# A change to a kernel

A Trainium2 kernel in raw Bass. Each change is traced through the code before it is run; then its result is given, and at the end why.

## The inputs

From the reference program:

~~~python
D_MODEL = 1024
BATCH = 1
SEQ = 256
DEPTH = 2
CONV_WIDTH = D_MODEL // 2
CONV_K = 3
N_HEADS = 8
QK_NOPE_DIM = 64
QK_ROPE_DIM = 32
V_HEAD_DIM = 64
QK_HEAD_DIM = QK_NOPE_DIM + QK_ROPE_DIM
Q_LORA_RANK = 256
KV_LORA_RANK = 128
ROPE_THETA = 10000.0
Q_BLOCK = 128
N_BRANCHES = 2
IN_COLS = 3 * CONV_WIDTH + Q_LORA_RANK + KV_LORA_RANK + QK_ROPE_DIM + N_BRANCHES * D_MODEL
N_EXPERTS = 16
N_GROUPS = 4
EXPERTS_PER_GROUP = N_EXPERTS // N_GROUPS
TOP_K = 2
D_EXPERT = 256
D_SHARED = 256
EPS = 1e-6
kernel_name = "hybrid_conv_mla_grouped_moe_adaln_encoder"
_drawn_inputs = setup_inputs
def setup_inputs(seed: int = 0) -> dict:
    key = jax.random.key(seed)
    ks = jax.random.split(key, 32)
    f32 = jnp.float32
    def nrm(k, shape, fan_in, mult=1.0):
        return jax.random.normal(k, shape, f32) * (mult * fan_in ** -0.5)
    def gain(k, shape):
        return 1.0 + 0.02 * jax.random.normal(k, shape, f32)
    x = jax.random.normal(ks[0], (BATCH, SEQ, D_MODEL), f32)
    c = jax.random.normal(ks[1], (BATCH, D_MODEL), f32)
    offset = jax.random.randint(ks[2], (BATCH, 1), 0, SEQ, dtype=jnp.int32)
    positions = jnp.broadcast_to(jnp.arange(SEQ, dtype=jnp.int32)[None, :], (BATCH, SEQ)) + offset
    L = DEPTH
    return {
        'x': x,
        'c': c,
        'positions': positions,
        'w_ada': nrm(ks[3], (L, D_MODEL, 6 * D_MODEL), D_MODEL, 0.5),
        'b_ada': 0.01 * jax.random.normal(ks[4], (L, 6 * D_MODEL), f32),
        'g_mix': gain(ks[5], (L, D_MODEL)),
        'g_ffn': gain(ks[6], (L, D_MODEL)),
        'w_in': nrm(ks[7], (L, D_MODEL, IN_COLS), D_MODEL),
        'conv_w': nrm(ks[8], (L, CONV_K, CONV_WIDTH), CONV_K),
        'g_q_a': gain(ks[9], (L, Q_LORA_RANK)),
        'w_uq': nrm(ks[10], (L, Q_LORA_RANK, N_HEADS * QK_HEAD_DIM), Q_LORA_RANK),
        'g_kv_a': gain(ks[11], (L, KV_LORA_RANK)),
        'w_ukv': nrm(ks[12], (L, KV_LORA_RANK, N_HEADS * (QK_NOPE_DIM + V_HEAD_DIM)), KV_LORA_RANK),
        'g_qn': gain(ks[13], (L, QK_HEAD_DIM)),
        'g_kn': gain(ks[14], (L, QK_HEAD_DIM)),
        'w_conv_out': nrm(ks[15], (L, CONV_WIDTH, D_MODEL), CONV_WIDTH),
        'w_attn_out': nrm(ks[16], (L, N_HEADS * V_HEAD_DIM, D_MODEL), N_HEADS * V_HEAD_DIM),
        'w_o': nrm(ks[17], (L, D_MODEL, D_MODEL), D_MODEL),
        'w_router': nrm(ks[18], (D_MODEL, N_EXPERTS), D_MODEL),
        'b_router': 0.01 * jax.random.normal(ks[19], (N_EXPERTS,), f32),
        'w_e_gate': nrm(ks[20], (L, N_EXPERTS, D_MODEL, D_EXPERT), D_MODEL),
        'w_e_up': nrm(ks[21], (L, N_EXPERTS, D_MODEL, D_EXPERT), D_MODEL),
        'w_e_down': nrm(ks[22], (L, N_EXPERTS, D_EXPERT, D_MODEL), D_EXPERT),
        'w_s_gate': nrm(ks[23], (L, D_MODEL, D_SHARED), D_MODEL),
        'w_s_up': nrm(ks[24], (L, D_MODEL, D_SHARED), D_MODEL),
        'w_s_down': nrm(ks[25], (L, D_SHARED, D_MODEL), D_SHARED),
    }
def setup_inputs(seed=0):
    import zlib
    import numpy as np
    out = dict(_drawn_inputs(seed))
    spreads = {}
    factors = {'g_q_a': 8.0, 'g_kv_a': 5.121, 'g_qn': 8.0, 'g_kn': 8.0}
    for name, (base, spread) in spreads.items():
        noise = np.random.default_rng([zlib.crc32(name.encode()), seed]).standard_normal(out[name].shape)
        drawn = base * np.exp(spread * noise) if base else spread * noise
        out[name] = __import__('jax').numpy.asarray(drawn.astype(out[name].dtype))
    for name, factor in factors.items():
        out[name] = (out[name] * factor).astype(out[name].dtype)
    return out
~~~

## The kernel

This version passes the check below. Parts that the changes do not touch are left out, as marked.

~~~python
from contextlib import ExitStack
import numpy as np
import concourse.bass as bass
from concourse import mybir
from concourse.alu_op_type import AluOpType as ALU
ACT = mybir.ActivationFunctionType
AX = mybir.AxisListType
F32 = mybir.dt.float32
BF16 = mybir.dt.bfloat16
I32 = mybir.dt.int32
P = 128
EPS = 1e-6
ROPE_THETA = 10000.0
BANK = 512
SLOTS = 64
CHUNK = 4096
RING = 5
class Signal:
    def __init__(self, sem, per_layer=1):
        self.sem, self.per_layer = sem, per_layer
    def __call__(self, layer, n=1):
        return self.sem, layer * self.per_layer + n
def trunk(nc, x, c, positions, w_ada, b_ada, g_mix, g_ffn, w_in, conv_w, g_q_a, w_uq, g_kv_a, w_ukv,
          g_qn, g_kn, w_conv_out, w_attn_out, w_o, w_router, b_router, w_e_gate, w_e_up, w_e_down,
          w_s_gate, w_s_up, w_s_down, out):
    _, S, D = x.shape
    L = w_in.shape[0]
    CW = w_conv_out.shape[1]
    QR, KR = w_uq.shape[1], w_ukv.shape[1]
    E, F = w_e_gate.shape[1], w_e_gate.shape[3]
    DH = g_qn.shape[1]
    NH = w_uq.shape[2] // DH
# ... lines 33 to 39 left out
    C = D // P
    NB = CW // P
    LAT = QR + KR + RD
    QB = QR // P
    PAIRS = E // 2
    GROUPS = S // SLOTS
    EXTRAS = 8
    assert 2 * S // SLOTS <= EXTRAS
    ITERS = EXTRAS // 2
    SCALE = DH ** -0.5
    FC = F // P
    UNITS = 22
# ... lines 52 to 55 left out
    o_ga = o_lat + LAT
    o_gb = o_ga + D
    with ExitStack() as ctx:
# ... lines 59 to 62 left out
        ring = sb("ring", [P, RING, CHUNK])
# ... lines 64 to 106 left out
        extra_expert = sb("extra_expert", [P, EXTRAS], I32)
# ... lines 108 to 124 left out
        qk = part(5128, T, 2, NH, DH)
# ... lines 126 to 128 left out
        qkT = part(10760, 2, 2, S)
# ... lines 130 to 149 left out
        s_act = part(16896, FC, S)
        aT = part(17408, FC, P)
# ... lines 152 to 165 left out
        psum = ctx.enter_context(nc.psum_tensor("psum", [P, 8, BANK], F32))
        slot_loaded = [signal(f"slot{i}_loaded") for i in range(RING)]
# ... lines 168 to 186 left out
        mod_ready = signal("mod_columns_ready")
# ... lines 188 to 205 left out
        unit_psum = signal("unit_in_psum", UNITS)
# ... lines 207 to 212 left out
        gb_tanh = signal("gate_b_tanh", 4)
        qkT_psum = signal("qk_turned", NH)
        qkT_ready = signal("qkT_ready", NH)
# ... lines 216 to 247 left out
        gu_psum = signal("gate_up_in_psum", PAIRS)
        tanh_ready = signal("expert_tanh_ready", PAIRS)
        act_ready = signal("expert_act_ready", PAIRS)
        aT_psum = signal("expert_act_turned", PAIRS)
        aT_ready = signal("aT_ready", PAIRS)
        down_psum = signal("down_in_psum", 2 * PAIRS)
        y_act = signal("y_by_scalar", PAIRS)
        y_dve = signal("y_by_vector", PAIRS)
        added_psum = signal("added_to_tokens", PAIRS)
        moe_psum = signal("moe_out_in_psum")
        moe_added = signal("moe_added", 1)
        extras_ready = signal("extras_listed")
        x_loaded_w = signal("extra_weights_loaded")
# ... lines 261 to 275 left out
        x_free = signal("extra_pass_done")
        chunks, number = [], {}
        def chunk(key, pieces, freed_by):
            number[key] = len(chunks)
            chunks.append((pieces, freed_by))
        def ada_chunks(s):
            w = w_ada[s // 3, :, (s % 3) * 4 * BANK:(s % 3 + 1) * 4 * BANK].rearrange("(c p) n -> p c n", p=P)
            for i in range(4):
                chunk(("ada", s, i), [(0, 2, w[:, 2 * i:2 * i + 2, :])], ada_sums(0, 4 * s + i + 1))
        def in_chunk(l, key, a, n, freed_by):
# ... lines 286 to 293 stand in the diff
            in_chunk(l, "cb", o_cb, CW, unit_psum(l, 6))
            chunk(("conv", l), [(0, NB, w_conv_out[l].rearrange("(c p) n -> p c n", p=P))], unit_psum(l, 10))
            for i in range(2):
# ... lines 297 to 304 stand in the diff
                chunk((f"wo{i}", l), [(0, C, w_o[l, :, i * BANK:(i + 1) * BANK].rearrange("(c p) n -> p c n", p=P))],
                      mix_psum(l, 2 + 2 * i))
            if l + 1 < L:
# ... lines 308 to 320 stand in the diff
            n = number[key]
            return slot_loaded[n % RING].sem, 16 * len(pieces_before(n))
        def pieces_before(n):
            return [q for i in range(n % RING, n + 1, RING) for q in chunks[i][0]]
        PRM = {}
        at = 0
        for l in range(L):
            for name, n in (("g_mix", C), ("g_ffn", C), ("g_q_a", QB), ("g_kv_a", 1), ("conv", 3 * NB)):
                PRM[name, l] = at
                at += n
        PRM["c"] = at
        NROWS = at + C
# ... lines 333 to 335 left out
        sh_of = lambda l, which: mod_cols[:, l % 2, 0, 0:C] if which == 0 else mod_cols[:, l % 2, 1, C:2 * C]
        block = ctx.enter_context(nc.Block())
# ... lines 338 to 366 stand in the diff
                    dst = ring[:, n % RING, :].rearrange("p (k n) -> p k n", k=k)[:, :, a:a + width]
                    sp.dma_start(dst, src).then_inc(slot_loaded[n % RING].sem, 16)
                for l in range(L):
                    if n == number["cc", l]:
                        if l:
                            sp.wait_ge(*up_psum(l - 1, 2 * T))
                        sp.dma_start(uq_sb, w_uq[l].rearrange("(c p) n -> p c n", p=P)).then_inc(latw_loaded.sem, 16)
                        sp.dma_start(ukv_sb, w_ukv[l]).then_inc(latw_loaded.sem, 16)
                    if n == number["shared", l]:
                        if l:
# ... lines 377 to 384 stand in the diff
        @block.gpsimd
        def _(gp):
# ... lines 387 to 407 left out
            def gates(l, which):
                gp.wait_ge(*ada_row_ready(0, 3 * l + 2 + which))
                if l:
                    gp.wait_ge(*(mix_added if which == 0 else moe_added)(l - 1))
                first = 0 if which == 0 else 2
                for j in range(2):
                    q = 32 * (first + j)
                    ins = gp.partition_broadcast(gate_rows[:, which, j * BANK:(j + 1) * BANK], ada_row[q:q + 1, :], P)
                    if j == 0:
                        link(ins)
                ins.then_inc(gate_ready.sem, 1)
# ... lines 419 to 431 stand in the diff
        def _(act):
            for l in range(L):
# ... lines 434 to 450 left out
            def load_bias(s):
                if s >= 2:
                    act.wait_ge(*ada_row_ready(0, s - 1))
                for j in range(4):
                    a = ((s % 3) * 4 + j) * BANK
                    act.dma_start(ada_bias[32 * j:32 * j + 32, s % 2, :],
                                  b_ada[s // 3, a:a + BANK].partition_broadcast(32)) \
                        .then_inc(bias_loaded[s % 2].sem, 16)
            def mod_columns(s, bank):
                act.wait_ge(*ada_turned(0, s + 1))
                src = psum[:, bank, :].rearrange("p (b j r) -> p j b r", b=4, r=32)[:, :, :, 0]
                nc.scalar.activation(mod_cols[:, (s // 3) % 2, s % 3, :].rearrange("p (j b) -> p j b", b=4), src,
                                     ACT.Identity).then_inc(mod_ready.sem, 1)
                if s + 2 < 3 * L:
                    load_bias(s + 2)
            def square_x(l, which):
                if which:
                    act.wait_ge(*mix_added(l))
                elif l:
# ... lines 470 to 493 left out
            mod_columns(0, 7)
            for l in range(L):
# ... lines 496 to 503 stand in the diff
                                         accum_out=sumsq[:, t, 0:1])
                    nc.scalar.activation(unused[:, t, QR:], psum[:, 2 + t, QR:QR + KR], ACT.Square,
                                         accum_out=sumsq[:, t, 1:2]).then_inc(lat_squares.sem, 1)
                def copy_cc(j):
                    act.wait_ge(*unit_psum(l, 2 * j + 1))
# ... lines 509 to 518 left out
                for n, (t, what, bank) in enumerate(((0, "q", 2), (0, "kv", 4), (1, "q", 6), (1, "kv", 2))):
                    act.wait_ge(*up_psum(l, n + 1))
                    if what == "q":
                        flat = qk[:, t, 0].rearrange("p h d -> p (h d)")
                        nc.scalar.activation(flat[:, 0:BANK], psum[:, bank, :], ACT.Identity)
                        nc.scalar.activation(flat[:, BANK:], psum[:, bank + 1, 0:NH * DH - BANK], ACT.Identity) \
                            .then_inc(qkv_copied.sem, 1)
                    else:
                        src = psum[:, bank:bank + 2, :].rearrange("p b (h d) -> p (b h) d", d=ND + VD)
                        nc.scalar.activation(qk[:, t, 1, :, 0:ND], src[:, :, 0:ND], ACT.Identity)
                        nc.scalar.activation(v_sb[:, t, :, :], src[:, :, ND:], ACT.Identity) \
                            .then_inc(qkv_copied.sem, 1)
                def square_qk(t):
# ... lines 532 to 535 left out
                    nc.scalar.activation(sq[:, :, :], qk[:, t].rearrange("p a h d -> p (a h) d"), ACT.Square) \
                        .then_inc(qk_squares.sem, 1)
                def copy_ya(j):
                    act.wait_ge(*unit_psum(l, 7 + j))
                    nc.scalar.activation(merged[:, 2 * j:2 * j + 2, :].rearrange("p c s -> p (c s)"),
                                         psum[:, j % 2, :], ACT.Identity, scale=0.5).then_inc(ya_ready.sem, 1)
                def tanh_unit(n):
                    act.wait_ge(*unit_psum(l, n + 1))
# ... lines 544 to 549 left out
                    else:
                        j = n - 14
                        nc.scalar.activation(tanh_b[:, 2 * j:2 * j + 2, :].rearrange("p c s -> p (c s)"),
                                             psum[:, n % 2, :], ACT.Tanh, scale=0.5).then_inc(gb_tanh.sem, 1)
# ... lines 554 to 558 left out
                copy_ya(3)
                tanh_unit(10)
                def copy_qkT(h):
                    act.wait_ge(*qkT_psum(l, h + 1))
                    if h >= 2:
                        act.wait_ge(*scores_psum(l, h - 1))
                    nc.scalar.activation(qkT[0:DH, h % 2].rearrange("p a s -> p (a s)"), psum[0:DH, 2 + h % 2, :],
                                         ACT.Identity).then_inc(qkT_ready.sem, 1)
                copy_qkT(0)
                for h in range(NH):
                    if h + 1 < NH:
                        copy_qkT(h + 1)
                    act.wait_ge(*bias_ready(l, h + 1))
# ... lines 572 to 574 left out
                        ins = nc.scalar.activation(probs[:, h % 2, t, :], psum[:, 4 + h % 2, t * S:(t + 1) * S], ACT.Exp,
                                                   bias=bias_m[:, h % 2, t:t + 1], scale=SCALE,
                                                   accum_out=denom[:, h % 2, t:t + 1])
                    ins.then_inc(exp_done.sem, 1)
                    if h < 7:
                        tanh_unit(11 + h)
                    act.wait_ge(*pT_psum(l, h + 1))
                    if h >= 2:
# ... lines 583 to 591 stand in the diff
                    mod_columns(3 * l + 3, 7)
                act.wait_ge(*router_psum(l))
                nc.scalar.activation(router_out[0:E, :], psum[0:E, 5, 0:S], ACT.Identity).then_inc(router_copied.sem, 1)
# ... lines 595 to 600 left out
                for n in range(0, 2 * C, 2):
                    half, q = divmod(n, C)
# ... lines 603 to 610 left out
                def copy_y(i):
                    act.wait_ge(*down_psum(l, 2 * i + 1))
                    nc.scalar.activation(y[:, 0:BANK], psum[:, 7, :], ACT.Identity).then_inc(y_act.sem, 1)
                for i in range(PAIRS + 1):
                    if i < PAIRS:
                        act.wait_ge(*gu_psum(l, i + 1))
                        nc.scalar.activation(e_tanh[:, i % 2, :], psum[:, 4 + i % 2, 0:F], ACT.Tanh, scale=0.5) \
                            .then_inc(tanh_ready.sem, 1)
                    if i >= 1:
                        act.wait_ge(*aT_psum(l, i))
                        nc.scalar.activation(aT.rearrange("p c s -> p (c s)"), psum[:, 6, 0:FC * P], ACT.Identity) \
# ... lines 622 to 624 left out
                listed = act.value_load(n_extras[0:1, 0:1], min_val=0, max_val=EXTRAS)
                before = act.value_load(passes_before[0:1, 0:1], min_val=0, max_val=L * ITERS)
                with act.Fori(0, ITERS) as j:
                    with act.If(listed > 2 * j):
# ... lines 629 to 638 left out
                        nc.scalar.activation(e_tanh[:, 0, :], psum[:, 7, 0:F], ACT.Tanh, scale=0.5) \
                            .then_inc(x_tanh.sem, 1)
                        act.wait_ge(x_aT_psum.sem, j + before + 1)
                        nc.scalar.activation(aT.rearrange("p c s -> p (c s)"), psum[:, 6, 0:FC * P],
                                             ACT.Identity).then_inc(x_aT.sem, 1)
                        act.wait_ge(x_down.sem, j + before + 1)
                        nc.scalar.activation(y[:, 0:BANK], psum[:, 4, :], ACT.Identity).then_inc(x_y_act.sem, 1)
        @block.vector
        def _(ve):
# ... lines 648 to 675 left out
            turn = 1.5 * 2.0 ** 23
# ... lines 677 to 682 left out
            link(nc.vector.tensor_scalar(angle[:, 2], angle[:, 1], turn, None, ALU.add))
            link(nc.vector.tensor_scalar(angle[:, 1], angle[:, 2], -turn, None, ALU.add))
# ... lines 685 to 691 left out
            def mean_squares(l, n, outs):
                for k, (dst, src, width) in enumerate(outs):
                    ins = nc.vector.tensor_scalar(dst, src, 1.0 / width, EPS, ALU.mult, ALU.add)
# ... lines 695 to 702 left out
            def add_bias(s, bank):
                ve.wait_ge(*ada_sums(0, 4 * s + 4))
                ve.wait_ge(bias_loaded[s % 2].sem, 64 * (s // 2 + 1))
                if s:
                    ve.wait_ge(*ada_turned(0, s))
                    if s % 3 == 0:
                        ve.wait_ge(*gate_ready(s // 3 - 1, 2))
                    elif s % 3 == 2:
                        ve.wait_ge(*gate_ready(s // 3, 1))
                nc.vector.tensor_tensor(ada_row[:, :], psum[:, bank, :], ada_bias[:, s % 2, :], ALU.add) \
                    .then_inc(ada_row_ready.sem, 1)
            def gains(s):
                l, k = divmod(s, 3)
                ve.wait_ge(*mod_ready(0, s + 1))
# ... lines 717 to 730 left out
            norm_x(0, 0)
            add_bias(0, 7)
            gains(0)
# ... lines 734 to 740 stand in the diff
                for t in range(T):
                    nc.vector.tensor_scalar(lat_n[:, t, 0:QR], psum[:, 2 + t, 0:QR], rstd[:, t:t + 1], None, ALU.mult)
                    nc.vector.tensor_scalar(lat_n[:, t, QR:], psum[:, 2 + t, QR:QR + KR], rstd[:, T + t:T + t + 1],
                                            None, ALU.mult)
                    nc.vector.tensor_copy(qk[:, t, 1, :, ND:],
# ... lines 746 to 749 left out
                for j in range(2):
                    ve.wait_ge(*cc_ready(l, j + 1))
                    ve.wait_ge(*unit_psum(l, 2 * j + 2))
# ... lines 753 to 766 left out
                for j in range(2):
                    ve.wait_ge(*unit_psum(l, 5 + j))
                    nc.vector.tensor_tensor(yc[:, 2 * j:2 * j + 2, :], psum[:, j, :].rearrange("p (c s) -> p c s", c=2),
                                            yc[:, 2 * j:2 * j + 2, :], ALU.mult).then_inc(conv_ready.sem, 1)
                for t in range(T):
                    ve.wait_ge(*qk_squares(l, t + 1))
                    link(nc.vector.tensor_reduce(rstd[:, :], sq[:, :, :], AX.X, ALU.add))
                    mean_squares(l, 3 + t, [(mean_sq[:, :], rstd[:, :], DH)])
                    flat = qk[:, t].rearrange("p a h d -> p (a h) d")
                    link(nc.vector.tensor_tensor(flat, flat, rstd[:, :].unsqueeze(2).broadcast_to([P, 2 * NH, DH]),
                                                 ALU.mult))
                    for a in range(2):
                        ins = nc.vector.tensor_tensor(qk[:, t, a], qk[:, t, a],
                                                      head_gain[:, l, a, :].unsqueeze(1).broadcast_to([P, NH, DH]),
# ... lines 781 to 787 left out
                    for dst, a, b in ((tmp[0], x1, cos), (tmp[1], x2, sin), (tmp[2], x2, cos), (tmp[3], x1, sin)):
                        ins = nc.vector.tensor_tensor(dst, a, b, ALU.mult)
# ... lines 790 to 802 left out
                for h in range(NH):
# ... lines 804 to 811 left out
                        ins = nc.vector.tensor_scalar(probs[:, h % 2, t, :], probs[:, h % 2, t, :],
                                                      denom[:, h % 2, t:t + 1], None, ALU.mult)
# ... lines 814 to 824 stand in the diff
                    ve.wait_ge(*unit_psum(l, 19 + j))
                    ve.wait_ge(*gb_tanh(l, j + 1))
                    nc.vector.scalar_tensor_tensor(out=cc_tmp[:, j % 2, :],
# ... lines 828 to 834 left out
                def add_gated(which, sig, order, done):
                    ve.wait_ge(*gate_ready(l, which + 1))
                    for n, (t, half) in enumerate(order):
# ... lines 838 to 840 left out
                        xs = x_sb[:, t, half * BANK:(half + 1) * BANK]
                        link(nc.vector.tensor_tensor(tmp, psum[:, 2 * t + half, :],
                                                     gate_rows[:, which, half * BANK:(half + 1) * BANK], ALU.mult))
# ... lines 844 to 847 left out
                if l + 1 < L:
                    add_bias(3 * l + 3, 7)
                modulate_half(l, 1)
                if l + 1 < L:
# ... lines 852 to 911 left out
                for n in range(1, 2 * C, 2):
                    half, q = divmod(n, C)
# ... lines 914 to 921 left out
                def list_extras():
# ... lines 923 to 950 left out
                    nc.vector.tensor_copy(extra_expert[:, :], expert_f)
                    for src, dst in ((slot_of, slot_x), (combine, combine_x)):
                        for t in range(T):
# ... lines 954 to 956 left out
                            link(nc.vector.tensor_reduce(dst[:, t, :], scratch_e, AX.X, ALU.add))
# ... lines 958 to 967 left out
                for i in range(PAIRS + 1):
                    if i == 2:
                        list_extras()
                    if i < PAIRS:
                        ve.wait_ge(*tanh_ready(l, i + 1))
                        a = e_act[:, i % 2, :]
                        link(nc.vector.scalar_tensor_tensor(out=a, in0=e_tanh[:, i % 2, :], scalar=1.0,
                                                            in1=psum[:, 4 + i % 2, 0:F], op0=ALU.add, op1=ALU.mult))
                        nc.vector.scalar_tensor_tensor(out=a, in0=a, scalar=0.5, in1=psum[:, 4 + i % 2, F:2 * F],
                                                       op0=ALU.mult, op1=ALU.mult).then_inc(act_ready.sem, 1)
                    if i >= 1:
                        ve.wait_ge(*down_psum(l, 2 * i))
                        nc.vector.tensor_copy(y[:, BANK:], psum[:, 6, :]).then_inc(y_dve.sem, 1)
                ve.wait_ge(*extras_ready(l))
                listed = ve.value_load(n_extras[0:1, 0:1], min_val=0, max_val=EXTRAS)
                before = ve.value_load(passes_before[0:1, 0:1], min_val=0, max_val=L * ITERS)
                with ve.Fori(0, ITERS) as j:
                    with ve.If(listed > 2 * j):
                        for t in range(T):
                            for k in range(2):
                                ins = nc.vector.tensor_scalar(onehot_x[:, t, k, :], slot_id[:, :],
                                                              slot_x[:, t, bass.ds(2 * j + k, 1)], None, ALU.is_equal)
                        ins.then_inc(x_onehot.sem, 1)
                        ve.wait_ge(x_onehot.sem, j + before + 1)
                        for t in range(T):
                            for k in range(2):
                                ins = nc.vector.tensor_scalar(weighted_x[:, t, k, :], onehot_x[:, t, k, :],
                                                              combine_x[:, t, bass.ds(2 * j + k, 1)], None, ALU.mult)
# ... lines 996 to 1004 left out
                        nc.vector.scalar_tensor_tensor(out=e_act[:, 0, :], in0=e_tanh[:, 0, :], scalar=1.0,
                                                       in1=psum[:, 7, 0:F], op0=ALU.add, op1=ALU.mult) \
                            .then_inc(x_act1.sem, 1)
                        ve.wait_ge(x_act1.sem, j + before + 1)
                        nc.vector.scalar_tensor_tensor(out=e_act[:, 0, :], in0=e_act[:, 0, :], scalar=0.5,
                                                       in1=psum[:, 7, F:2 * F], op0=ALU.mult, op1=ALU.mult) \
                            .then_inc(x_act.sem, 1)
                        ve.wait_ge(x_down.sem, j + before + 1)
                        nc.vector.tensor_copy(y[:, BANK:], psum[:, 5, :]).then_inc(x_y_dve.sem, 1)
                ve.wait_ge(*moe_psum(l))
                add_gated(1, moe_psum, [(t, h) for t in range(T) for h in range(2)], moe_added)
        @block.tensor
# ... lines 1017 to 1024 stand in the diff
                        q = 2 * i + k
                        for j in range(4):
                            ins = nc.tensor.matmul(psum[32 * j:32 * j + 32, bank, :], c_act[:, q, :],
                                                   w[:, k, j * BANK:(j + 1) * BANK], start=q == 0, stop=q == C - 1)
                    ins.then_inc(ada_sums.sem, 1)
            def ada_turn(s, bank):
                pe.wait_ge(*ada_row_ready(0, s + 1))
                for b in range(4):
                    ins = turn(psum[:, bank, b * P:(b + 1) * P], ada_row[:, b * P:(b + 1) * P])
                ins.then_inc(ada_turned.sem, 1)
            def turn_x(l, which):
                pe.wait_ge(*xn_ready(l, which + 1))
                for b in range(4):
                    for k in range(2):
                        for t in range(T):
                            q = 2 * b + k
                            ins = turn(psum[:, 3 + b, k * S + t * P:k * S + (t + 1) * P], xn[:, t, q * P:(q + 1) * P])
                    ins.then_inc(xnT_ready.sem, 1)
            def unit(l, n, w, src, k, a):
# ... lines 1044 to 1050 left out
                ins.then_inc(unit_psum.sem, 1)
            def bank_emptied(l, n):
# ... lines 1053 to 1063 left out
                if p < 18:
                    return gb_tanh(l, p - 13)
                return yb_gated(l, p - 17)
            pe.wait_ge(*consts(0, 6))
            pe.wait_ge(params_loaded.sem, 16 * (7 * L + 3 + T))
            turn(psum[:, 6, 0:NROWS], rows[0:NROWS, :]).then_inc(cols_psum.sem, 1)
            pe.wait_ge(*c_ready(0))
# ... lines 1071 to 1082 stand in the diff
                w = slot(("lat", l), C)
                for t in range(T):
                    for q in range(C):
# ... lines 1086 to 1093 left out
                for t in range(T):
                    pe.wait_ge(*lat_ready(l, t + 1))
                    for b in range(QB + 1):
                        ins = turn(psum[:, 4 + t, b * P:(b + 1) * P], lat_n[:, t, b * P:(b + 1) * P])
# ... lines 1098 to 1100 left out
                def up_q(t, bank):
                    for a, n in ((0, BANK), (BANK, NH * DH - BANK)):
                        for q in range(QB):
                            ins = nc.tensor.matmul(psum[:, bank + a // BANK, 0:n], latT[:, q, t * P:(t + 1) * P],
                                                   uq_sb[:, q, a:a + n], start=q == 0, stop=q == QB - 1)
                    ins.then_inc(up_psum.sem, 1)
                def up_kv(t, bank):
                    for a in range(2):
                        ins = nc.tensor.matmul(psum[:, bank + a, :], latT[:, QB, t * P:(t + 1) * P],
                                               ukv_sb[:, a * BANK:(a + 1) * BANK], start=True, stop=True)
# ... lines 1111 to 1118 stand in the diff
                conv_unit(4, "cb", 0)
                pe.wait_ge(*qkv_copied(l, 1))
                up_kv(1, 2)
# ... lines 1122 to 1125 left out
                    unit(l, 6 + j, slot(("conv", l), NB), yc, NB, j * S)
                def gate_unit(n):
                    key = ("ga%d" if n < 14 else "gb%d") % ((n - 10) % 4 // 2)
                    pe.wait_ge(*loaded((key, l)))
                    unit(l, n, slot((key, l), C), hT, C, (n % 2) * S)
                def turn_qk(h):
                    if h >= 2:
                        pe.wait_ge(*qkT_ready(l, h - 1))
                    for a in range(2):
                        for t in range(T):
                            ins = turn(psum[0:DH, 2 + h % 2, a * S + t * P:a * S + (t + 1) * P], qk[:, t, a, h, :])
                    ins.then_inc(qkT_psum.sem, 1)
                def turn_probs(h):
                    pe.wait_ge(*probs_ready(l, h + 1))
                    if h:
                        pe.wait_ge(*pT_ready(l, h))
                    for k in range(T):
                        for t in range(T):
                            ins = turn(psum[:, 6, k * S + t * P:k * S + (t + 1) * P],
# ... lines 1145 to 1159 left out
                for h in range(NH):
                    if h + 1 < NH:
                        turn_qk(h + 1)
                    pe.wait_ge(*qkT_ready(l, h + 1))
                    if h >= 2:
                        pe.wait_ge(*exp_done(l, h - 1))
                    for t in range(T):
                        ins = nc.tensor.matmul(psum[:, 4 + h % 2, t * S:(t + 1) * S],
                                               qkT[0:DH, h % 2, 0, t * P:(t + 1) * P], qkT[0:DH, h % 2, 1, :],
                                               start=True, stop=True)
                    ins.then_inc(scores_psum.sem, 1)
# ... lines 1171 to 1196 stand in the diff
                    for t in range(T):
                        for q in range(C):
                            ins = nc.tensor.matmul(psum[:, 2 * t + half, :], merged[:, q, t * P:(t + 1) * P], w[:, q, :],
                                                   start=q == 0, stop=q == C - 1)
                        ins.then_inc(mix_psum.sem, 1)
                if l + 1 < L:
                    ada_products(3 * l + 3, 7)
                turn_x(l, 1)
                if l + 1 < L:
                    ada_turn(3 * l + 3, 7)
# ... lines 1207 to 1214 left out
                def shared_block(m, bank, sig=None):
                    for q in range(C):
                        ins = nc.tensor.matmul(psum[:, bank, (m % FC) * S:(m % FC + 1) * S], w[:, q, m * P:(m + 1) * P],
# ... lines 1218 to 1222 left out
                for t in range(T):
                    ins = turn(psum[:, 6, t * E:(t + 1) * E], router_out[0:E, t * P:(t + 1) * P])
# ... lines 1225 to 1228 left out
                if l + 1 < L:
                    pe.wait_ge(*mod_ready(0, 3 * l + 4))
# ... lines 1231 to 1239 left out
                for t in range(T):
                    for half in range(2):
                        for q in range(FC):
                            ins = nc.tensor.matmul(psum[:, 2 * t + half, :], s_act[:, q, t * P:(t + 1) * P],
                                                   sdown_sb[:, q, half * BANK:(half + 1) * BANK],
# ... lines 1245 to 1248 left out
                for n in range(2 * C):
                    half, q = divmod(n, C)
# ... lines 1251 to 1258 left out
                for b in range(4):
                    pe.wait_ge(*(hE_act if b % 2 == 0 else hE_dve)(l, (2 * C - 4 + b) // 2 + 1))
                    for k in range(2):
                        for t in range(T):
                            j = 2 * b + k
                            ins = turn(psum[:, 4 + b, k * S + t * P:k * S + (t + 1) * P],
                                       weighted[:, t, 2 * j:2 * j + 2, :].rearrange("p e s -> p (e s)"))
                    ins.then_inc(combT_psum.sem, 1)
                def gate_up(i):
                    pe.wait_ge(*loaded(("gu", l, 2 * i)))
                    pe.wait_ge(*loaded(("gu", l, 2 * i + 1)))
                    if i >= 2:
                        pe.wait_ge(*act_ready(l, i - 1))
                    elif i == 0:
                        pe.wait_ge(*combT_act(l, 2))
                        pe.wait_ge(*combT_dve(l, 2))
                    for q in range(C):
                        for k in range(2):
                            ins = nc.tensor.matmul(psum[k * SLOTS:(k + 1) * SLOTS, 4 + i % 2, :], hE[:, q, 2 * i + k, :],
                                                   slot(("gu", l, 2 * i + k), C)[:, q, :], start=q == 0,
                                                   stop=q == C - 1)
                    ins.then_inc(gu_psum.sem, 1)
                def turn_act(i):
# ... lines 1282 to 1284 left out
                    for q in range(FC):
                        ins = turn(psum[:, 6, q * P:(q + 1) * P], e_act[:, i % 2, q * P:(q + 1) * P])
                    ins.then_inc(aT_psum.sem, 1)
                def down(i):
                    pe.wait_ge(*loaded(("down", l, i)))
                    pe.wait_ge(*aT_ready(l, i + 1))
                    w = slot(("down", l, i), 2 * FC)
                    if i:
                        pe.wait_ge(*y_act(l, i))
                    for half in range(2):
                        for q in range(FC):
                            for k in range(2):
                                ins = nc.tensor.matmul(psum[k * SLOTS:(k + 1) * SLOTS, 7 - half, :],
                                                       aT[:, q, k * SLOTS:(k + 1) * SLOTS],
                                                       w[:, k * FC + q, half * BANK:(half + 1) * BANK],
                                                       start=q == 0, stop=q == FC - 1)
                        ins.then_inc(down_psum.sem, 1)
                def add_tokens(i):
                    pe.wait_ge(*y_act(l, i + 1))
                    pe.wait_ge(*y_dve(l, i + 1))
                    for t in range(T):
                        for half in range(2):
                            ins = nc.tensor.matmul(psum[:, 2 * t + half, :], combT[:, i, t * P:(t + 1) * P],
                                                   y[:, half * BANK:(half + 1) * BANK], start=False,
                                                   stop=i == PAIRS - 1)
                    ins.then_inc(added_psum.sem, 1)
                for i in range(PAIRS + 2):
                    if i < PAIRS:
                        gate_up(i)
                    if 1 <= i <= PAIRS:
# ... lines 1315 to 1317 left out
                    if 1 <= i <= PAIRS:
                        down(i - 1)
                if l == 0:
                    turn(psum[:, 7, 0:P], ident[:, :]).then_inc(x_free.sem, 1)
# ... lines 1322 to 1328 stand in the diff
                        for q in range(C):
                            for t in range(T):
                                ins = nc.tensor.matmul(psum[:, 4 + q % 2, (q // 2) * P:(q // 2 + 1) * P],
# ... lines 1332 to 1336 left out
                        for t in range(T):
                            ins = turn(psum[:, 6, t * P:(t + 1) * P], weighted_x[:, t].rearrange("p e s -> p (e s)"))
# ... lines 1339 to 1341 left out
                        pe.wait_ge(x_loaded_w.sem, j * F_LOADED + before * F_LOADED + F_LOADED)
                        for q in range(C):
                            for k in range(2):
                                w = ring[:, (first + k) % RING, :].rearrange("p (c n) -> p c n", c=C)
# ... lines 1346 to 1349 left out
                        for q in range(FC):
                            ins = turn(psum[:, 6, q * P:(q + 1) * P], e_act[:, 0, q * P:(q + 1) * P])
                        ins.then_inc(x_aT_psum.sem, 1)
                        pe.wait_ge(x_aT.sem, j + before + 1)
                        w = ring[:, (first + 2) % RING, :].rearrange("p (k n) -> p k n", k=2 * FC)
                        for half in range(2):
                            for q in range(FC):
                                for k in range(2):
                                    ins = nc.tensor.matmul(psum[k * SLOTS:(k + 1) * SLOTS, 4 + half, :],
                                                           aT[:, q, k * SLOTS:(k + 1) * SLOTS],
                                                           w[:, k * FC + q, half * BANK:(half + 1) * BANK],
                                                           start=q == 0, stop=q == FC - 1)
# ... lines 1362 to 1364 left out
                        for t in range(T):
                            for half in range(2):
                                ins = nc.tensor.matmul(psum[:, 2 * t + half, :], combT[:, 0, t * P:(t + 1) * P],
                                                       y[:, half * BANK:(half + 1) * BANK], start=False,
                                                       stop=True, skip_group_check=True)
                        ins.then_inc(x_free.sem, 1)
                turn(psum[:, 4, 0:P], ident[:, :]).then_inc(moe_psum.sem, 1)
_INS = ["x", "c", "positions", "w_ada", "b_ada", "g_mix", "g_ffn", "w_in", "conv_w", "g_q_a", "w_uq", "g_kv_a",
        "w_ukv", "g_qn", "g_kn", "w_conv_out", "w_attn_out", "w_o", "w_router", "b_router", "w_e_gate", "w_e_up",
        "w_e_down", "w_s_gate", "w_s_up", "w_s_down"]
# ... lines 1375 to 1388 left out
~~~

## The check

Each version is built for the chip and then run in the instruction-level simulator with its race detector on. The run must end, and the outputs must be finite and agree with the reference within bounds. A version can fail by a data race, a semaphore race, a deadlock, NaN or inf, wrong values, a read of memory that it has not written, or a refusal by the build. The simulator fills memory that was never written with NaN and refuses most reads of bytes that still belong to an earlier tile.

## Change 1, to the kernel above

~~~diff
--- before.py
+++ after.py
@@ -286,8 +286,6 @@
             chunk((key, l), [(0, C, w_in[l, :, a:a + n].rearrange("(c p) n -> p c n", p=P))], freed_by)
         ada_chunks(0)
         for l in range(L):
-            if l:
-                ada_chunks(3 * l + 1)
             in_chunk(l, "lat", o_lat, LAT, lat_psum(l, T))
             in_chunk(l, "cc", o_cc, CW, unit_psum(l, 3))
             in_chunk(l, "cx", o_cx, CW, unit_psum(l, 4))
@@ -297,8 +295,7 @@
                 in_chunk(l, f"ga{i}", o_ga + i * BANK, BANK, unit_psum(l, 12 + 2 * i))
             for i in range(2):
                 in_chunk(l, f"gb{i}", o_gb + i * BANK, BANK, unit_psum(l, 16 + 2 * i))
-            if l == 0:
-                ada_chunks(1)
+            ada_chunks(3 * l + 1)
             ada_chunks(3 * l + 2)
             chunk(("attn", l), [(0, NB, w_attn_out[l].rearrange("(c p) n -> p c n", p=P))], unit_psum(l, UNITS))
             for i in range(2):
@@ -308,13 +305,16 @@
                 ada_chunks(3 * l + 3)
             chunk(("shared", l), [(0, C, w_s_gate[l].rearrange("(c p) n -> p c n", p=P)),
                                   (F, C, w_s_up[l].rearrange("(c p) n -> p c n", p=P))], s_up_psum(l))
-            for i in range(PAIRS):
-                for k in range(2):
-                    chunk(("gu", l, 2 * i + k),
-                          [(0, C, w_e_gate[l, 2 * i + k].rearrange("(c p) n -> p c n", p=P)),
-                           (F, C, w_e_up[l, 2 * i + k].rearrange("(c p) n -> p c n", p=P))], gu_psum(l, i + 1))
-                chunk(("down", l, i), [(0, 2 * FC, w_e_down[l, 2 * i:2 * i + 2].rearrange("e (c p) n -> p (e c) n", p=P))],
-                      down_psum(l, 2 * i + 2))
+            for i in range(PAIRS + 1):
+                for e in range(2 * i, min(2 * i + 2, E)):
+                    chunk(("gu", l, e), [(0, C, w_e_gate[l, e].rearrange("(c p) n -> p c n", p=P)),
+                                         (F, C, w_e_up[l, e].rearrange("(c p) n -> p c n", p=P))], gu_psum(l, i + 1))
+                if i:
+                    chunk(("down", l, i - 1),
+                          [(0, 2 * FC, w_e_down[l, 2 * i - 2:2 * i].rearrange("e (c p) n -> p (e c) n", p=P))],
+                          down_psum(l, 2 * i))
+            for k in range(3):
+                chunk(("extra", l, k), [], moe_psum(l))
         def slot(key, k):
             return ring[:, number[key] % RING, :].rearrange("p (k n) -> p k n", k=k)
         def loaded(key):
@@ -338,29 +338,39 @@
         @block.sync
         def _(sp):
             sp.dma_start(x_sb[:, :, :], x[0].rearrange("(t p) d -> p t d", p=P)).then_inc(x_loaded.sem, 16)
-            def load_extras(l, n):
+            def load_pair(l, j):
+                slots = [ring[:, number["extra", l, k] % RING, :] for k in range(3)]
+                for k in range(2):
+                    e = sp.value_load(extra_expert[0:1, bass.ds(2 * j + k, 1)], min_val=0, max_val=E - 1)
+                    dst = slots[k].rearrange("p (c n) -> p c n", c=C)
+                    for at, w in ((0, w_e_gate), (F, w_e_up)):
+                        sp.dma_start(dst[:, :, at:at + F], w[l, bass.ds(e, 1)].rearrange("e (c p) n -> p (e c) n", p=P)) \
+                            .then_inc(x_loaded_w.sem, 16)
+                    dst = slots[2].rearrange("p (k n) -> p k n", k=2 * FC)
+                    sp.dma_start(dst[:, k * FC:(k + 1) * FC, :],
+                                 w_e_down[l, bass.ds(e, 1)].rearrange("e (c p) n -> p (e c) n", p=P)) \
+                        .then_inc(x_loaded_w.sem, 16)
+            def load_first_extras(l):
+                for k in range(3):
+                    sp.wait_ge(*chunks[number["extra", l, k] - RING][1])
                 sp.wait_ge(*extras_ready(l))
-                for k in range(3):
-                    sp.wait_ge(*chunks[n + k - RING][1])
                 listed = sp.value_load(n_extras[0:1, 0:1], min_val=0, max_val=EXTRAS)
+                with sp.If(listed > 0):
+                    load_pair(l, 0)
+                return listed
+            def load_further_extras(l, listed):
                 before = sp.value_load(passes_before[0:1, 0:1], min_val=0, max_val=L * ITERS)
-                with sp.Fori(0, ITERS) as j:
+                with sp.Fori(1, ITERS) as j:
                     with sp.If(listed > 2 * j):
                         sp.wait_ge(x_free.sem, j + before + 1)
-                        for k in range(2):
-                            e = sp.value_load(extra_expert[0:1, bass.ds(2 * j + k, 1)], min_val=0, max_val=E - 1)
-                            dst = ring[:, (n + k) % RING, :].rearrange("p (c n) -> p c n", c=C)
-                            dst_down = ring[:, (n + 2) % RING, :].rearrange("p (k n) -> p k n", k=2 * FC)
-                            for at, w in ((0, w_e_gate), (F, w_e_up)):
-                                sp.dma_start(dst[:, :, at:at + F],
-                                             w[l, bass.ds(e, 1)].rearrange("e (c p) n -> p (e c) n", p=P)) \
-                                    .then_inc(x_loaded_w.sem, 16)
-                            sp.dma_start(dst_down[:, k * FC:(k + 1) * FC, :],
-                                         w_e_down[l, bass.ds(e, 1)].rearrange("e (c p) n -> p (e c) n", p=P)) \
-                                .then_inc(x_loaded_w.sem, 16)
-                sp.wait_ge(*moe_psum(l))
+                        load_pair(l, j)
             for n, (pieces, _) in enumerate(chunks):
-                if n >= RING:
+                for l in range(L):
+                    if n == number["extra", l, 0]:
+                        listed = load_first_extras(l)
+                    if n == number["extra", l, 2] + RING - 2:
+                        load_further_extras(l, listed)
+                if n >= RING and pieces:
                     sp.wait_ge(*chunks[n - RING][1])
                 for a, k, src in pieces:
                     width = src.shape[2]
@@ -377,8 +387,7 @@
                             sp.wait_ge(*s_down_psum(l - 1))
                         sp.dma_start(sdown_sb[:, :, :], w_s_down[l].rearrange("(c p) n -> p c n", p=P)) \
                             .then_inc(sdown_loaded.sem, 16)
-                    if n == number["down", l, PAIRS - 1]:
-                        load_extras(l, n + 1)
+            load_further_extras(L - 1, listed)
             sp.wait_ge(*moe_added(L - 1))
             sp.dma_start(out[0].rearrange("(t p) d -> p t d", p=P), x_sb[:, :, :]).then_inc(out_stored.sem, 16)
             sp.wait_ge(out_stored.sem, 16)
@@ -419,13 +428,10 @@
                 gp.wait_ge(*gate_ready(l, which + 1))
             for l in range(L):
                 power(l, 1, T)
-                if l:
-                    gates(l, 0)
                 power(l, 2, 2 * T)
                 power(l, 3, 2 * NH)
                 power(l, 4, 2 * NH)
-                if l == 0:
-                    gates(l, 0)
+                gates(l, 0)
                 gates(l, 1)
                 power(l, 5, T)
         @block.scalar
@@ -496,8 +502,6 @@
                 if l:
                     square_x(l, 0)
                 modulate_half(l, 0)
-                if l:
-                    mod_columns(3 * l + 1, 7)
                 for t in range(T):
                     act.wait_ge(*lat_psum(l, t + 1))
                     nc.scalar.activation(unused[:, t, 0:QR], psum[:, 2 + t, 0:QR], ACT.Square,
@@ -583,9 +587,9 @@
                         act.wait_ge(*pv_psum(l, h - 1))
                     nc.scalar.activation(probsT[:, h % 2].rearrange("p a s -> p (a s)"), psum[:, 6, :],
                                          ACT.Identity).then_inc(pT_ready.sem, 1)
-                if l == 0:
-                    mod_columns(1, 0)
-                mod_columns(3 * l + 2, 2)
+                    if h == 12:
+                        mod_columns(3 * l + 1, 0)
+                mod_columns(3 * l + 2, 1)
                 square_x(l, 1)
                 modulate_half(l, 1)
                 if l + 1 < L:
@@ -734,7 +738,6 @@
             for l in range(L):
                 if l:
                     norm_x(l, 0)
-                    add_bias(3 * l + 1, 7)
                 modulate_half(l, 0)
                 ve.wait_ge(*lat_squares(l, T))
                 mean_squares(l, 2, [(mean_sq[:, 0:T], sumsq[:, :, 0], QR), (mean_sq[:, T:2 * T], sumsq[:, :, 1], KR)])
@@ -814,11 +817,11 @@
                     ins.then_inc(probs_ready.sem, 1)
                     if h < 3:
                         gate_a(1 + h)
+                    if h == 11:
+                        add_bias(3 * l + 1, 0)
                     if h >= 2 and h % 2 == 0:
                         copy_oT(h // 2 - 1)
-                if l == 0:
-                    add_bias(1, 0)
-                add_bias(3 * l + 2, 2)
+                add_bias(3 * l + 2, 1)
                 copy_oT(NH // 2 - 1)
                 gains(3 * l + 2)
                 for j in range(4):
@@ -1017,8 +1020,8 @@
         def _(pe):
             def turn(dst, src):
                 return nc.tensor.transpose(dst, src, ident[0:src.shape[0], 0:src.shape[0]])
-            def ada_products(s, bank):
-                for i in range(4):
+            def ada_products(s, bank, parts=range(4)):
+                for i in parts:
                     pe.wait_ge(*loaded(("ada", s, i)))
                     w = slot(("ada", s, i), 2)
                     for k in range(2):
@@ -1071,12 +1074,7 @@
             ada_products(0, 7)
             ada_turn(0, 7)
             for l in range(L):
-                if l:
-                    pe.wait_ge(*y_act(l - 1, PAIRS))
-                    ada_products(3 * l + 1, 7)
                 turn_x(l, 0)
-                if l:
-                    ada_turn(3 * l + 1, 7)
                 pe.wait_ge(*hT_act(l, 1))
                 pe.wait_ge(*hT_dve(l, 1))
                 pe.wait_ge(*loaded(("lat", l)))
@@ -1111,8 +1109,6 @@
                     ins.then_inc(up_psum.sem, 1)
                 pe.wait_ge(*latT_ready(l, T))
                 pe.wait_ge(latw_loaded.sem, 32 * (l + 1))
-                if l:
-                    pe.wait_ge(*mod_ready(0, 3 * l + 2))
                 up_q(0, 2)
                 up_kv(0, 4)
                 up_q(1, 6)
@@ -1171,26 +1167,25 @@
                     if h < 7:
                         gate_unit(11 + h)
                     else:
-                        if l == 0:
-                            pe.wait_ge(*gb_tanh(l, 3))
-                            ada_products(1, 0)
-                        pe.wait_ge(*qkT_ready(l, NH - 1))
-                        ada_products(3 * l + 2, 2)
-                        if l == 0:
-                            ada_turn(1, 0)
+                        k, part_no = divmod(h - 7, 4)
+                        if k < 2:
+                            if part_no == 0:
+                                pe.wait_ge(*gb_tanh(l, 3 + k))
+                            ada_products(3 * l + 1 + k, k, [part_no])
                     turn_probs(h)
+                    if h == 12:
+                        ada_turn(3 * l + 1, 0)
                     if h:
                         apply_probs(h - 1)
-                ada_turn(3 * l + 2, 2)
+                ada_turn(3 * l + 2, 1)
                 apply_probs(NH - 1)
                 pe.wait_ge(*oT_ready(l, NH // 2))
                 pe.wait_ge(*loaded(("attn", l)))
-                if l == 0:
-                    pe.wait_ge(*mod_ready(0, 2))
                 for j in range(4):
+                    if j < 2:
+                        pe.wait_ge(*mod_ready(0, 3 * l + 2 + j))
                     unit(l, 18 + j, slot(("attn", l), NB), oT, NB, j * S)
                 pe.wait_ge(*merged_ready(l, 4))
-                pe.wait_ge(*mod_ready(0, 3 * l + 3))
                 for half in range(2):
                     pe.wait_ge(*loaded((f"wo{half}", l)))
                     w = slot((f"wo{half}", l), C)
@@ -1322,7 +1317,7 @@
                 pe.wait_ge(*extras_ready(l))
                 listed = pe.value_load(n_extras[0:1, 0:1], min_val=0, max_val=EXTRAS)
                 before = pe.value_load(passes_before[0:1, 0:1], min_val=0, max_val=L * ITERS)
-                first = number["down", l, PAIRS - 1] + 1
+                first = number["extra", l, 0]
                 with pe.Fori(0, ITERS) as j:
                     with pe.If(listed > 2 * j):
                         pe.wait_ge(x_onehot.sem, j + before + 1)
~~~

### Trace

1. Hunks in order.
- Chunk list: `ada_chunks(3 * l + 1)` moves behind the gate weights for both layers. Ring order changes.
- Expert chunks: "down" i-1 now follows "gu" of i. Three empty "extra" chunks per layer are freed by `moe_psum(l)`.
- SP: `load_extras` splits into `load_first_extras` and `load_further_extras`. It touches ring slots, `x_loaded_w`, `x_free`, `n_extras` and `extra_expert`.
- GpSimd: `gates(l, 0)` always follows the four `power` calls.
- ACT: `mod_columns(3l+1)` moves into the head loop under `if h == 12`, bank 0. `mod_columns(3l+2)` moves from bank 2 to bank 1.
- DVE: `add_bias(3l+1, 0)` under `if h == 11`; `add_bias(3l+2, 1)` after the loop.
- PE: `ada_products` takes `parts`. The head loop issues one part per trip from h = 7. `ada_turn(3l+1, 0)` is under `if h == 12`. The waits on `mod_ready` move to units 18 and 19. `first` becomes `number["extra", l, 0]`.

2. Chunk numbering. Are the new keys defined before use? `chunk(("extra", l, k), [], moe_psum(l))` fills `number` for both layers before the block starts. For i = 0 the pair loop emits gu 0 and 1; i = 1 emits gu 2, 3 and down 0; i = 8 has `range(16, 16)`, which is empty, and emits down 7. All 16 gu and 8 down chunks exist. An empty piece list adds nothing to `pieces_before`, so the `slot_loaded` counts stay consistent.

3. Extras in the ring. With extra 0 at number N, the slots are N, N+1 and N+2 mod 5. `load_first_extras` waits for the freers of N-5, N-4 and N-3, the previous holders of exactly those slots. Chunks N+3 and N+4 use the other two slots. `load_further_extras` runs before chunk N+5, the first to reuse N's slot, and that chunk waits on `chunks[n - RING][1]`, which is `moe_psum(l)`. Pass j = 0 no longer waits on `x_free`, but the three freer waits cover its slots. On the printed lines the slot accounting holds.

4. Head loop trip count. What is NH? `NH = w_uq.shape[2] // DH`, and `w_uq` has `N_HEADS * QK_HEAD_DIM` = 8 × 96 = 768 columns, with DH = 96. So NH = 8. The printed `NH * DH - BANK` = 256 and the four oT blocks of 128 rows (8 × 64) agree. `for h in range(NH)` runs h = 0..7 on PE, ACT and DVE.

5. PE head loop, layer 0.
- h = 0: `gate_unit(11)`. h = 3: `gate_unit(14)`. h = 6: `gate_unit(17)`, bank 1.
- h = 7: `divmod(0, 4)` gives k = 0, part_no = 0. PE waits `gb_tanh(0, 3)`, then runs `ada_products(1, 0, [0])`.

Is bank 0 free there? Its last gate unit is 16, n % 2 = 0, read by `tanh_unit(16)` with j = 2, which is the third `gb_tanh` increment. That wait orders the bank, so no conflict arises. The loop ends after this trip. Parts 1, 2 and 3 of s = 1 need h = 8, 9, 10, and all of s = 2 needs h = 11..14. None is issued.

6. Count of `ada_sums`. `ins.then_inc(ada_sums.sem, 1)` fires once per part. Section 0 gives 4 and the single part gives 5. Nothing else on PE raises it before `ada_products(3 * l + 3, 7)`, which lies behind the attention output.

7. The guarded calls. `if h == 11: add_bias(3 * l + 1, 0)` on DVE and `if h == 12` on ACT and PE are Python tests on h in 0..7, so none of the three emits an instruction. Section 1 never gets a bias, a turn or mod columns.

8. After the loop, layer 0.
- DVE reaches `add_bias(2, 1)` and waits `ada_sums(0, 4 * 2 + 4)` = 12, against a value of 5.
- PE reaches `ada_turn(2, 1)` and waits `ada_row_ready(0, 3)`. The only increment so far is from `add_bias(0, 7)`, so the value is 1. The next would come from DVE, stopped above.
- ACT reaches `mod_columns(2, 1)` and waits `ada_turned(0, 3)`, with value 1.
- GpSimd in `gates(0, 0)` waits `ada_row_ready(0, 2)`, value 1.
- SP cannot finish the ada chunks: chunk ("ada", 1, 1) is freed at `ada_sums` 6, so the chunk five later never loads.

Could anything release PE? Its later increments all follow `ada_turn(2, 1)` on its own stream, and the Trainium skill describes each engine as having its own instruction stream, synchronised with the others only through semaphores. No route around the wait exists.

9. Does something fail before that point? Up to h = 6 the PE stream keeps its old order. In layer 0 the removed `if l:` blocks were not present. The removed `qkT_ready(l, NH - 1)` wait guarded bank 2 for section 2, which now uses bank 1. In bank 1, section 2 is never written at all. GpSimd's `gates(0, 0)` already came after `power(l, 4, ...)` in layer 0. The extras loads lie far behind the stopped SP stream, so no race of theirs can appear first. Lines 572-574 and 1145-1159 are left out, but the printed loop headers fix the trip count.

10. Other operands. The `parts=range(4)` default keeps section 0 and `ada_products(3 * l + 3, 7)` whole. `start=q == 0` stays right for part 0. No new operand looks illegal, so the build has no printed ground for refusal.

11. Weighing. The schedule of 15 slots, h = 7 to 12 and beyond, is written for more heads than the eight that exist. On every schedule, layer 0 should stop with DVE waiting for `ada_sums` 12 at value 5, PE for `ada_row_ready` 3 at value 1, and ACT and GpSimd behind them. No race or bad value precedes it on the printed lines. The forecast is a deadlock.

Verdict before the run: it deadlocks (chance of passing: 2 in 100).

### Result

The version deadlocked.

~~~text
DeadlockException: Deadlock detected!
simulate(): machine quiescent with 24 timeline(s) still parked — deadlock:
  Core 0: DVE waits for PE, PE waits for DVE.
  The program has branches, so an instruction said to be still to come may never run.
  Core 0: DVE is stuck at I-1458 (EventSemaphore, just before kernel.py:716): ada_sums (Sem122) is 5 and must be >= 12. PE I-2965 (Matmult, kernel.py:1030) would add 1, but c
~~~

## Trying a fix

Steps 4 to 8 found this fault. The message's `ada_sums` 5 is section 0's four parts plus part 0 of section 1; its 12 is the wait of `add_bias(2, 1)` on DVE, since with `NH` = 8 the trips 8 to 14 never run.

~~~diff
--- before.py
+++ after.py
@@ -588,5 +588,5 @@
                     nc.scalar.activation(probsT[:, h % 2].rearrange("p a s -> p (a s)"), psum[:, 6, :],
                                          ACT.Identity).then_inc(pT_ready.sem, 1)
-                    if h == 12:
+                    if h == NH - 1:
                         mod_columns(3 * l + 1, 0)
                 mod_columns(3 * l + 2, 1)
@@ -818,5 +818,5 @@
                     if h < 3:
                         gate_a(1 + h)
-                    if h == 11:
+                    if h == NH - 1:
                         add_bias(3 * l + 1, 0)
                     if h >= 2 and h % 2 == 0:
@@ -1168,11 +1168,9 @@
                         gate_unit(11 + h)
                     else:
-                        k, part_no = divmod(h - 7, 4)
-                        if k < 2:
-                            if part_no == 0:
-                                pe.wait_ge(*gb_tanh(l, 3 + k))
-                            ada_products(3 * l + 1 + k, k, [part_no])
+                        for k in range(2):
+                            pe.wait_ge(*gb_tanh(l, 3 + k))
+                            ada_products(3 * l + 1 + k, k)
                     turn_probs(h)
-                    if h == 12:
+                    if h == NH - 1:
                         ada_turn(3 * l + 1, 0)
                     if h:
~~~

Trip 7 now issues all eight parts, so layer 0 reaches `ada_sums` 12. DVE adds bias after its last `probs_ready`, PE turns after `turn_probs(7)`, and ACT follows, with no circular wait. Banks 0 and 1 are guarded by `gb_tanh` 3 and 4, then by `mod_ready` before units 18 and 19. The main risk is the new order of the extra-expert loads, which the deadlock hid; its slot accounting holds on the printed lines. Chance of passing: 86 in 100.

The patched version passed the check.

The run confirms that all eight parts and the guarded calls now run, and that the kernel with the re-ordered extras loading passes this check. How many extra experts the checked inputs list is not printed, so the pass does not show which of the extra passes ran. The version was not run on a chip. The patch cures the fault without a wait beyond those that the change wrote. It gives up spreading the parts over trips: both sections are issued in trip 7, and `parts` in `ada_products` is left unused. No other place needs mending on the printed lines.

## Why change 1 failed

The deciding rule is semaphore counting: a wait can end only if enough increments are issued to reach its value, and none of those needed lies behind a wait that only the waiting engine can release by going on. It rests on the code and on the separate instruction streams that step 8 takes from the Trainium skill.

Before the change, in layer 0, the `else` branch of the last trip issued both sections whole, and their bias, turn and columns stood behind no test for a later trip.

A chip would hang too (not run): the Trainium skill's page on debugging hangs names unsatisfiable semaphore waits as a cause.

The trace in hindsight. Step 4 decided it by fixing `NH` at 8, and steps 5 to 8 gave the counts on which the forecast rests. One detail of step 1 is wrong, without effect on the verdict: in layer 0 `ada_chunks(1)` already stood behind the gate weights, so only the later layer's chunks move. Step 9 rested partly on left-out loop bodies but leaned on printed headers; the first run showed no failure before the deadlock. That run did not test the extras loading of step 3. The patched version keeps that loading as it stands and passes. The trace named no second fault, and the runs showed none.

To carry over. When work is spread over the trips of a static loop by guards such as `if h == 12`, compute the trip count from the input shapes, then check that every guard whose work is waited for fires and that the increments issued reach the next wait's value.
